# A change to a kernel

A Trainium2 kernel in raw Bass. Each change is traced through the code before it is run; then its result is given, and at the end why.

## The inputs

From the reference program:

~~~python
D_MODEL = 2048
BATCH = 1
SEQ = 256
DEPTH = 1
MEM_LEN = 256
HEAD_DIM = 128
D_MIX = D_MODEL
N_MOBA_HEADS = D_MIX // 2 // HEAD_DIM
MOBA_WIDTH = N_MOBA_HEADS * HEAD_DIM
N_MEM_HEADS = 4
MEM_WIDTH = N_MEM_HEADS * HEAD_DIM
POOL_WIDTH = D_MIX - MOBA_WIDTH - MEM_WIDTH
POOL_WINDOWS = (2, 4, 8, 16)
N_POOL_GROUPS = len(POOL_WINDOWS)
POOL_GROUP_DIM = POOL_WIDTH // N_POOL_GROUPS
MOBA_BLOCK = 256
MOBA_TOPK = 3
QUERY_CHUNK = 32
EPS = 1e-6
IN_SIZES = (MOBA_WIDTH, MOBA_WIDTH, MOBA_WIDTH, MOBA_WIDTH,
            POOL_WIDTH, POOL_WIDTH,
            MEM_WIDTH, MEM_WIDTH)
D_IN = sum(IN_SIZES)
IN_OFFSETS = [int(o) for o in np.cumsum(IN_SIZES)[:-1]]
kernel_name = "hybrid_moba_pool_memory_layer"
_drawn_inputs = setup_inputs
def setup_inputs(seed: int = 0) -> dict:
    key = jax.random.key(seed)
    ks = jax.random.split(key, 11)
    f32 = jnp.float32
    x = jax.random.normal(ks[0], (BATCH, SEQ, D_MODEL), f32)
    mem = jax.random.normal(ks[1], (BATCH, MEM_LEN, D_MODEL), f32)
    norm_g = 1.0 + 0.02 * jax.random.normal(ks[2], (DEPTH, D_MODEL), f32)
    mem_norm_g = 1.0 + 0.02 * jax.random.normal(ks[3], (DEPTH, D_MODEL), f32)
    w_in = jax.random.normal(ks[4], (DEPTH, D_MODEL, D_IN), f32) * D_MODEL ** -0.5
    w_mem_kv = jax.random.normal(ks[5], (DEPTH, D_MODEL, 2 * MEM_WIDTH), f32) * D_MODEL ** -0.5
    w_pool = jax.random.normal(ks[6], (DEPTH, N_POOL_GROUPS, POOL_GROUP_DIM, POOL_GROUP_DIM), f32) * POOL_GROUP_DIM ** -0.5
    pool_scale = 1.0 + 0.1 * jax.random.normal(ks[7], (DEPTH, POOL_WIDTH), f32)
    w_out = jax.random.normal(ks[8], (DEPTH, D_MIX, D_MODEL), f32) * D_MIX ** -0.5
    final_norm_g = 1.0 + 0.02 * jax.random.normal(ks[9], (D_MODEL,), f32)
    return {"x": x, "mem": mem, "norm_g": norm_g, "mem_norm_g": mem_norm_g,
            "w_in": w_in, "w_mem_kv": w_mem_kv, "w_pool": w_pool,
            "pool_scale": pool_scale, "w_out": w_out, "final_norm_g": final_norm_g}
def setup_inputs(seed=0):
    import zlib
    import numpy as np
    out = dict(_drawn_inputs(seed))
    spreads = {}
    factors = {'norm_g': 7.001, 'mem_norm_g': 8.0, 'final_norm_g': 2.789}
    for name, (base, spread) in spreads.items():
        noise = np.random.default_rng([zlib.crc32(name.encode()), seed]).standard_normal(out[name].shape)
        drawn = base * np.exp(spread * noise) if base else spread * noise
        out[name] = __import__('jax').numpy.asarray(drawn.astype(out[name].dtype))
    for name, factor in factors.items():
        out[name] = (out[name] * factor).astype(out[name].dtype)
    return out
~~~

## The kernel

This version passes the check below. Parts that the changes do not touch are left out, as marked.

~~~python
from contextlib import ExitStack
import concourse.bass as bass
from concourse import mybir
F32 = mybir.dt.float32
F32R = mybir.dt.float32r
ALU = mybir.AluOpType
ACT = mybir.ActivationFunctionType
AX = mybir.AxisListType
P = 128
D = 2048
S = 256
M = 256
HD = 128
KT = D // P
COLS = 512
NF = COLS // P
TH = S // P
EPS = 1e-6
SCALE = HD ** -0.5
WINDOWS = (2, 4, 8, 16)
PAD = WINDOWS[-1] // 2
MASKED = -3.0e35
TPP = 2
PPG = KT // TPP
MC = TPP * P
RAW = 8
HALVED = 3
MEM_CHUNKS = (1, 2, 4, 8, 12)
SPLIT = 4
(MK, MV, Q0, Q1, K0, K1, V0, V1, GA0, GA1, U, GP, QM, GM, OUT0) = range(15)
GROUPS = OUT0 + D // COLS
LAST = GROUPS - 1
PIECES = GROUPS * PPG
TOKENS_ON_ROWS = (MV, V0, V1)
CAUSAL_JOBS = {V1: 0, GA0: 1}
MEM_JOB = GM
JOBS = (V1, GA0, GM)
FACTOR = {Q0: SCALE, Q1: SCALE, QM: SCALE, GA0: 0.5, GA1: 0.5, GP: 0.5, GM: 0.5}
BRANCHES = (V1, GA0, GP, GM)
SQUARE_STEPS = {16: (0,), 17: (1,), 18: (2,), 19: (3,), 24: (4,), 25: (5,), 26: (6,), 27: (7,)}
X_FIRST = PPG + 2
X_GAIN, POOL_SCALE = 0, KT
X_MEAN, X_SPREAD = 20, 22
GATES = (GA0, GA1, GP, GM)
def build(nc, x, mem, x_t, mem_head, columns, w_in, w_mem_kv, w_pool, w_out, final_g, out):
    with ExitStack() as ctx:
        def sb(name, shape, dt=F32, stack=ctx):
            return stack.enter_context(nc.sbuf_tensor(name, shape, dt))
        def sem(name):
            return ctx.enter_context(nc.semaphore(name))
        w_raw = sb("w_raw", [P, RAW, TPP, COLS])
        w_hi = sb("w_hi", [P, SPLIT, TPP, COLS], F32R)
# ... lines 53 to 58 left out
        mem_raw = sb("mem_raw", [P, KT + KT * S], F32, early)
# ... lines 60 to 64 left out
        memT = sb("memT", [P, KT, 2, S], F32R, early)
# ... lines 66 to 91 left out
        squares = sb("squares", [P, D // 2], F32, early)
        end_scaled = sb("end_scaled", [P, TH, COLS], F32, early)
        early.close()
        probs_end = sb("probs_end", [P, 2 * NF, 2 * S])
# ... lines 96 to 109 left out
        rsum = sb("rsum", [P, NF, 2])
        ssq_in = sb("ssq_in", [P, 2, TH, 2])
        ms_in = sb("ms_in", [P, 2, TH])
        rstd_in = sb("rstd_in", [P, 2, TH])
        ssq = sb("ssq", [P, TH, D // COLS])
        sst = sb("sst", [P, TH])
        ms = sb("ms", [P, TH])
        rstd = sb("rstd", [P, TH])
        power = sb("power", [P, 2])
        ps = ctx.enter_context(nc.psum_tensor("ps", [P, 8, 512], F32))
        landed = [sem(f"landed{i}") for i in range(RAW)]
        first_landed = [sem(f"first_landed{i}") for i in range(HALVED)]
        cols_landed = sem("cols_landed")
        mem_first_landed = sem("mem_first_landed")
        wp_landed = sem("wp_landed")
        mem_landed = [sem(f"mem_landed{i}") for i in range(len(MEM_CHUNKS))]
        x_landed = [sem(f"x_landed{i}") for i in range(PPG)]
        rows_landed = [sem(f"rows_landed{i}") for i in range(2 * TH)]
        fg_landed = sem("fg_landed")
        res_landed = sem("res_landed")
        hi_done = sem("hi_done")
        lo_done = sem("lo_done")
        piece_used = sem("piece_used")
        consts_ready = sem("consts_ready")
        ones_ready = sem("ones_ready")
        pool_self = sem("pool_self")
        first_hi = sem("first_hi")
        first_lo = sem("first_lo")
        squared = sem("squared")
        ms_ready = sem("ms_ready")
        rstd_ready = sem("rstd_ready")
        table_loaded = sem("table_loaded")
        diag_ready = sem("diag_ready")
        spread = sem("spread")
        spread_read = sem("spread_read")
        mk_scaled = sem("mk_scaled")
        mem_hi = sem("mem_hi")
        mem_lo = sem("mem_lo")
        x_hi = sem("x_hi")
        x_lo = sem("x_lo")
        mv_scaled = sem("mv_scaled")
        part_b_ready = sem("part_b_ready")
        evacuated = sem("evacuated")
        scores_ready = sem("scores_ready")
        max_ready = sem("max_ready")
        exp_done = sem("exp_done")
        probs_ready = sem("probs_ready")
        probs_turned = sem("probs_turned")
        probsT_ready = sem("probsT_ready")
        pv_done = sem("pv_done")
# ... lines 160 to 180 left out
        kv_dram, in_dram, out_w_dram = w_mem_kv, w_in, w_out
# ... lines 182 to 184 left out
        def mem_columns(i):
            return slice(KT + MEM_CHUNKS[i] * S, KT + (*MEM_CHUNKS, KT)[i + 1] * S)
        def mem_t(kt):
            return mem_raw[:, KT + kt * S:KT + (kt + 1) * S]
        def bank0(g):
            return 4 * (g % 2)
        def halves_of(n):
            if LAST * PPG <= n < LAST * PPG + SPLIT:
                return w_end[:, n % SPLIT, 0], w_end[:, n % SPLIT, 1]
            return w_hi[:, n % SPLIT], w_lo[:, n % SPLIT]
        def pieces_to_split(n):
            ahead = n - (LAST * PPG - SPLIT)
            if ahead < 0:
                return range(n + SPLIT, n + SPLIT + 1)
            return range(min(n + SPLIT + ahead, PIECES), min(n + SPLIT + ahead + 2, PIECES))
        block = ctx.enter_context(nc.Block())
        @block.sync
        def _(sp):
            def mem_slices(i):
                sp.dma_start(mem_raw[:, mem_columns(i)], mem_head[:, mem_columns(i)]).then_inc(mem_landed[i], 16)
            def first_half(a):
                sp.dma_start(w_raw[:, a, 0], kv_dram[0, a, :, 0]).then_inc(first_landed[a], 16)
            def second_half(a):
                sp.dma_start(w_raw[:, a, 1], kv_dram[0, a, :, 1]).then_inc(landed[a], 16)
            sp.dma_start(mem_raw[:, 0:KT + S], mem_head[:, 0:KT + S]).then_inc(mem_first_landed, 16)
            second_half(0)
            mem_slices(1)
# ... lines 212 to 216 left out
            for a in range(HALVED, PPG):
                if TPP * a in MEM_CHUNKS:
                    mem_slices(MEM_CHUNKS.index(TPP * a))
                sp.dma_start(w_raw[:, a], kv_dram[0, a]).then_inc(landed[a], 16)
            sp.dma_start(cols[:, :], columns).then_inc(cols_landed, 16)
            for a in range(PPG):
                sp.wait_ge(lo_done, a + 1)
                sp.dma_start(w_raw[:, a], kv_dram[1, a]).then_inc(landed[a], 16)
                sp.dma_start(x_t_raw[:, TPP * a:TPP * (a + 1)], x_t[:, TPP * a:TPP * (a + 1)]
                             ).then_inc(x_landed[a], 16)
# ... lines 227 to 237 left out
            for h in range(TH):
# ... lines 239 to 242 left out
                sp.wait_ge(finished_act, h + 1)
                sp.dma_start(out_dram[h, :, D - COLS:], end_scaled[:, h]).then_inc(stored, 16)
            sp.wait_ge(stored, 16 * 4 * TH)
        @block.gpsimd
        def _(pool):
            pool.memset(ones[:, :], 1.0).then_inc(ones_ready, 1)
            pool.memset(ident[:, :], 0.0).then_inc(pool_self, 1)
            pool.memset(mask[:, :], 0.0).then_inc(pool_self, 1)
            pool.memset(power[:, :], -0.5).then_inc(consts_ready, 1)
            pool.wait_ge(pool_self, 2)
            pool.affine_select(out=ident[:, :], in_=ident[:, :], compare_op=ALU.not_equal, fill=1.0, base=0,
                               pattern=[[-1, P]], channel_multiplier=1).then_inc(consts_ready, 1)
            pool.affine_select(out=mask[:, :], in_=mask[:, :], compare_op=ALU.is_ge, fill=MASKED, base=0,
                               pattern=[[-1, P]], channel_multiplier=1).then_inc(consts_ready, 1)
            for t in range(WINDOWS[-1]):
                pool.memset(inv_cnt[:, :, t:t + 1], 1.0 / (t + 1)).then_inc(pool_self, 1)
            pool.wait_ge(pool_self, 2 + WINDOWS[-1])
            for i, w in enumerate(WINDOWS):
                pool.memset(inv_cnt[:, i, w - 1:], 1.0 / w).then_inc(consts_ready, 1)
            for i in range(2):
                pool.wait_ge(ms_ready, i + 1)
                pool.tensor_tensor(rstd_in[:, i], ms_in[:, i], power[:, :], ALU.pow).then_inc(rstd_ready, 1)
            pool.wait_ge(evacuated, MK + 1)
            pool.wait_ge(spread_read, 2)
            pool.tensor_tensor(mkT[:, :, :], mkT[:, :, :], mem_rstd[:, :, :].to_broadcast([P, NF, M]),
                               ALU.mult).then_inc(mk_scaled, 1)
            pool.wait_ge(pv_done, 4)
            for buf in (u_pad, sum_a, sum_b):
                pool.memset(buf[:, :, 0:PAD], 0.0).then_inc(pads_zero, 1)
            for i, g in enumerate(GATES):
                pool.wait_ge(gate_tanh, i + 1)
                pool.wait_ge(att_ready, 2 * (i + 1))
                pool.tensor_tensor(gate[:, :, :], gate[:, :, :], att[:, i % 2], ALU.mult).then_inc(gate_att, 1)
            pool.wait_ge(fg_landed, 16)
            for g in range(OUT0, LAST):
                c = (g - OUT0) * COLS
                pool.wait_ge(sq_done, TH * (g - OUT0 + 1))
                for h in range(TH):
                    pool.tensor_tensor(x_res[:, h, c:c + COLS], x_res[:, h, c:c + COLS], fg[:, c:c + COLS],
                                       ALU.mult).then_inc(weighted, 1)
            for h in range(TH):
                pool.wait_ge(ms2_ready, h + 1)
                pool.tensor_tensor(rstd[:, h:h + 1], ms[:, h:h + 1], power[:, 0:1], ALU.pow).then_inc(rstd2_ready, 1)
        @block.tensor
        def _(pe):
            def spread_rstd(bank):
                for h in range(TH):
                    m = pe.matmul(ps[:, bank, h * P:(h + 1) * P], ones[:, :], diag[:, h], start=True, stop=True)
                m.then_inc(spread, 1)
            def rows_are_features(n, moving):
                hi, lo = halves_of(n)
                g, a = divmod(n, PPG)
                for t in range(TPP):
                    kt = a * TPP + t
                    if n < HALVED and t == 1:
                        pe.wait_ge(mem_lo, kt + 1)
                        pe.wait_ge(lo_done, n + 1)
                    for pair in ((0, 1), (2, 3)):
                        for f in pair:
                            pe.matmul(ps[:, bank0(g) + f, :], hi[:, t, f * P:(f + 1) * P], moving[:, kt],
                                      start=(kt == 0), stop=(kt == KT - 1), skip_group_check=True)
                        for f in pair if kt else ():
                            m = pe.matmul(ps[:, bank0(g) + f, 0:S], lo[:, t, f * P:(f + 1) * P], moving[:, kt, 0],
                                          start=False, stop=(kt == KT - 1), skip_group_check=True)
                    if n == 0 and t == 0:
                        pe.wait_ge(first_lo, 1)
                    if kt == 0:
                        for f in range(NF):
                            pe.matmul(ps[:, bank0(g) + f, 0:S], lo[:, t, f * P:(f + 1) * P], moving[:, kt, 0],
                                      start=False, stop=False, skip_group_check=True)
                m.then_inc(piece_used, 1)
            def rows_are_tokens(n, stationary, halves=range(TH)):
                hi, lo = halves_of(n)
                g, a = divmod(n, PPG)
                for t in range(TPP):
                    kt = a * TPP + t
                    for h in halves:
                        acc = ps[:, bank0(g) + h, :]
                        tok = slice(h * P, (h + 1) * P)
                        pe.matmul(acc, stationary[:, kt, 0, tok], hi[:, t, :], start=(kt == 0), stop=False)
                        pe.matmul(acc, stationary[:, kt, 0, tok], lo[:, t, :], start=False, stop=False)
                        m = pe.matmul(acc, stationary[:, kt, 1, tok], hi[:, t, :], start=False, stop=(kt == KT - 1))
                return m
            def scores(g, pair):
                for f in range(2 * pair, 2 * pair + 2):
                    b = bank0(g + 1) + f
                    if g == MEM_JOB:
                        pe.wait_ge(mk_scaled, 1)
                        for h in range(TH):
                            m = pe.matmul(ps[:, b, h * M:(h + 1) * M], qmT[:, f, h * P:(h + 1) * P], mkT[:, f, :],
                                          start=True, stop=True)
                    else:
                        head = NF * CAUSAL_JOBS[g] + f
                        pe.matmul(ps[:, b, 0:P], qT[:, head, 0:P], kT[:, head, 0:P], start=True, stop=True)
                        m = pe.matmul(ps[:, b, P:P + S], qT[:, head, P:S], kT[:, head, :], start=True, stop=True)
                m.then_inc(scores_ready, 1)
            def turn_probs(g, pair):
                pe.wait_ge(probs_ready, 2 * JOBS.index(g) + pair + 1)
                for f in range(2 * pair, 2 * pair + 2):
                    b = bank0(g + 1) + f
                    if g == MEM_JOB:
                        for h in range(TH):
                            for k in range(TH):
                                m = pe.transpose(ps[:, b, k * S + h * P:k * S + (h + 1) * P],
                                                 probs_end[:, f, h * M + k * P:h * M + (k + 1) * P], ident[:, :])
                    else:
                        for c in range(3):
                            m = pe.transpose(ps[:, b, c * P:(c + 1) * P], probs[:, f, c * P:(c + 1) * P], ident[:, :])
                m.then_inc(probs_turned, 1)
            def weigh_values(g, pair):
# ... lines 353 to 355 left out
                for f in range(2 * pair, 2 * pair + 2):
                    b = bank0(g + 1) + f
                    if g == MEM_JOB:
                        for k in range(TH):
                            m = pe.matmul(ps[:, b, 0:S], mv[:, k, f * HD:(f + 1) * HD],
                                          probs_end[:, NF + f, k * S:(k + 1) * S], start=(k == 0), stop=(k == 1))
                    else:
                        c = (NF * CAUSAL_JOBS[g] + f) * HD
                        pe.matmul(ps[:, b, 0:S], v[:, 0, c:c + HD], probsT[:, f, 0:S], start=True, stop=False)
                        m = pe.matmul(ps[:, b, P:S], v[:, 1, c:c + HD], probsT[:, f, S:S + P],
                                      start=False, stop=True)
                m.then_inc(pv_done, 1)
            def keep_warm(count, bank):
                for i in range(count):
                    pe.matmul(ps[:, bank, 0:P], ones[:, :], ones[:, :], start=True, stop=True)
            pe.wait_ge(ones_ready, 1)
            keep_warm(10, 7)
            for n in range(PIECES):
                g, a = divmod(n, PPG)
                if a == 0 and 2 <= g < OUT0 + 2:
                    pe.wait_ge(evacuated, g - 1)
                if a == 0 and g >= OUT0 + 2:
                    pe.wait_ge(summed, g - 1 - OUT0)
                if a == 0 and g - 1 in BRANCHES:
                    pe.wait_ge(att_ready, 2 * (BRANCHES.index(g - 1) + 1))
                if a == 0 and g == Q1:
                    pe.wait_ge(spread_read, 1)
                if g == MK:
                    pe.wait_ge(mem_lo, TPP * (a + 1) if a >= HALVED else TPP * a + 1)
                if g == Q0:
                    pe.wait_ge(x_lo, a + 1)
                if a == 0 and g == V1:
                    pe.wait_ge(spread_read, 2)
                if g >= OUT0 and a % 2 == 0:
                    pe.wait_ge(y_lo, min(a // 2 + 1, len(GATES)))
                if n == 0:
                    pe.wait_ge(first_hi, 1)
                elif n < HALVED:
                    pe.wait_ge(first_lo, n + 1)
                else:
                    pe.wait_ge(lo_done, n + 1)
                if g == LAST:
                    m = rows_are_tokens(n, yT, range(0, 1))
                    if a == PPG - 1:
                        m.then_inc(half_used, 1)
                elif g >= OUT0:
                    rows_are_tokens(n, yT).then_inc(piece_used, 1)
                elif g in TOKENS_ON_ROWS:
                    rows_are_tokens(n, memT if g == MV else xT).then_inc(piece_used, 1)
                else:
                    rows_are_features(n, memT if g == MK else xT)
                if n == X_SPREAD:
                    pe.wait_ge(diag_ready, 1)
                    spread_rstd(7)
                if g == V0 and a == 2:
                    pe.wait_ge(diag_ready, 2)
                    spread_rstd(3)
                if g in JOBS:
# ... lines 414 to 422 left out
                    if a == 6:
                        weigh_values(g, 1)
                if g == GP and a == 5:
                    pe.wait_ge(wp_landed, 16)
                    pe.wait_ge(pooled_ready, NF)
                    for i in range(NF):
                        m = pe.matmul(ps[:, bank0(g + 1) + i, 0:S], wp[:, i, :], u_pad[:, i, PAD:], start=True, stop=True)
                    m.then_inc(mixed, 1)
            for a in range(PPG):
                m = rows_are_tokens(LAST * PPG + a, yT, range(1, 2))
            m.then_inc(half_used, 1)
        @block.scalar
        def _(act):
            def split_hi(n):
                if SPLIT <= n < LAST * PPG:
                    act.wait_ge(piece_used, n - SPLIT + 1)
                elif n == LAST * PPG:
                    act.wait_ge(piece_used, OUT0 * PPG)
                elif n >= LAST * PPG + SPLIT:
                    act.wait_ge(piece_used, n - 2 * SPLIT + 1)
                act.wait_ge(landed[n % RAW], 16 * (n // RAW + 1))
                act.activation(halves_of(n)[0], w_raw[:, n % RAW], ACT.Copy).then_inc(hi_done, 1)
            def split_first_hi(n, t):
                if t == 0:
                    act.wait_ge(first_landed[n], 16)
                    act.activation(w_hi[:, n, 0], w_raw[:, n, 0], ACT.Copy).then_inc(first_hi, 1)
                else:
                    act.wait_ge(landed[n], 16)
                    act.activation(w_hi[:, n, 1], w_raw[:, n, 1], ACT.Copy).then_inc(hi_done, 1)
            def square_rows(k):
                i, h, c = k // 4, k // 2 % 2, k % 2
                act.wait_ge(rows_landed[k // 2], 16)
                part = rows[:, h, c * D // 2:(c + 1) * D // 2]
                act.activation(part, part, ACT.Square, accum_out=ssq_in[:, i, h, c:c + 1]).then_inc(squared, 1)
            def mem_to_hi(kts):
                for kt in kts:
                    if kt == 0:
                        act.wait_ge(mem_first_landed, 16)
                    elif kt in MEM_CHUNKS:
                        act.wait_ge(mem_landed[MEM_CHUNKS.index(kt)], 16)
                    act.activation(memT[:, kt, 0], mem_t(kt), ACT.Copy,
                                   scale=mem_raw[:, kt:kt + 1]).then_inc(mem_hi, 1)
            def x_to_hi(b):
                act.wait_ge(x_landed[b], 16)
                for kt in (2 * b, 2 * b + 1):
                    m = act.activation(xT[:, kt, 0], x_t_raw[:, kt], ACT.Copy,
                                       scale=cols[:, X_GAIN + kt:X_GAIN + kt + 1])
                m.then_inc(x_hi, 1)
            def exps(g, pair):
                j = 2 * JOBS.index(g) + pair
                act.wait_ge(max_ready, j + 1)
                if j == 0:
                    act.wait_ge(mk_scaled, 1)
                for f in range(2 * pair, 2 * pair + 2):
                    for h in range(TH):
                        c, w = (h * M, M) if g == MEM_JOB else (h * P, P + h * P)
                        dst = probs_end if g == MEM_JOB else probs
                        m = act.activation(dst[:, f, c:c + w], ps[:, bank0(g + 1) + f, c:c + w], ACT.Exp,
                                           scale=rstd_in[:, 0, h:h + 1],
                                           bias=nmax[:, f, h:h + 1], accum_out=sums[:, f, h:h + 1])
                m.then_inc(exp_done, 1)
            def copy_probsT(g, pair):
                j = 2 * JOBS.index(g) + pair
                act.wait_ge(probs_turned, j + 1)
                w = 2 * S if g == MEM_JOB else S + P
                b = bank0(g + 1) + 2 * pair
                dst = probs_end[:, NF + 2 * pair:NF + 2 * pair + 2] if g == MEM_JOB else probsT[:, 2 * pair:2 * pair + 2]
                act.activation(dst[:, :, 0:w], ps[:, b:b + 2, 0:w], ACT.Copy).then_inc(probsT_ready, 1)
            def copy_att(g, pair):
                j = JOBS.index(g)
                act.wait_ge(pv_done, 2 * j + pair + 1)
                if g == MEM_JOB:
                    act.wait_ge(y_ready, 2)
                b = bank0(g + 1) + 2 * pair
                act.activation(att[:, min(j, 1), 2 * pair:2 * pair + 2], ps[:, b:b + 2, 0:S],
                               ACT.Copy).then_inc(att_ready, 1)
            def square_sum(h, c, i):
                if sq_count[0]:
                    act.wait_ge(sq_done, sq_count[0])
                act.activation(squares[:, 0:c.stop - c.start], x_res[:, h, c], ACT.Square, scale=D ** -0.5,
                               accum_out=ssq[:, h, i:i + 1]).then_inc(sq_done, 1)
                sq_count[0] += 1
            sq_count = [0]
            act.dma_start(w_raw[:, 0, 0], kv_dram[0, 0, :, 0]).then_inc(first_landed[0], 16)
            act.dma_start(mem_raw[:, mem_columns(0)], mem_head[:, mem_columns(0)]).then_inc(mem_landed[0], 16)
            act.wait_ge(ones_ready, 1)
            act.activation(nmax[:, 0, 0:1], ones[:, 0:1], ACT.Exp).then_inc(table_loaded, 1)
            for n in range(HALVED):
                for t in range(TPP):
                    mem_to_hi((TPP * n + t,))
                    split_first_hi(n, t)
            for n in range(PIECES):
                g, a = divmod(n, PPG)
                if a == PPG - 1 and g < OUT0 and g not in TOKENS_ON_ROWS:
                    act.wait_ge(piece_used, n + 1)
                    if g >= 1:
                        act.wait_ge(evacuated, g)
                    if g - 1 in GATES:
                        act.wait_ge(y_ready, GATES.index(g - 1) + 1)
                    act.activation(part_b[:, :, :], ps[:, bank0(g):bank0(g) + NF, S:2 * S], ACT.Copy,
                                   scale=FACTOR.get(g, 1.0)).then_inc(part_b_ready, 1)
                if g == MK and a + HALVED < PPG:
                    mem_to_hi((TPP * (a + HALVED), TPP * (a + HALVED) + 1))
                if n == 0:
                    split_hi(3)
# ... lines 528 to 570 left out
                if g - 1 in GATES:
                    i = GATES.index(g - 1)
                    if a == 1:
                        act.wait_ge(y_ready, i + 1)
                        act.activation(yT[:, NF * i:NF * (i + 1), 0], gate[:, :, :], ACT.Copy).then_inc(y_hi, 1)
                if OUT0 <= g < LAST and a == PPG - 1:
                    c = (g - OUT0) * COLS
                    act.wait_ge(summed, g - OUT0 + 1)
                    for h in range(TH):
                        square_sum(h, slice(c, c + COLS), g - OUT0)
            for h in range(TH):
                act.wait_ge(summed, LAST - OUT0 + h + 1)
                square_sum(h, end, LAST - OUT0)
                act.wait_ge(end_weighted, h + 1)
                act.wait_ge(rstd2_ready, h + 1)
                act.activation(end_scaled[:, h], end_scaled[:, h], ACT.Copy, scale=rstd[:, h:h + 1]).then_inc(finished_act, 1)
        @block.vector
        def _(dve):
            steps = [0]
            def settle(ins):
                steps[0] += 1
                ins.then_inc(dve_self, 1)
                dve.wait_ge(dve_self, steps[0])
            def split_lo(n):
                hi, lo = halves_of(n)
                dve.wait_ge(hi_done, n + 1)
                dve.tensor_tensor(lo, w_raw[:, n % RAW], hi.bitcast(F32), ALU.subtract).then_inc(lo_done, 1)
            def mean_square(i):
                dve.wait_ge(squared, 4 * i + 4)
                settle(dve.tensor_reduce(ms_in[:, i], ssq_in[:, i], AX.X, ALU.add))
                dve.tensor_scalar(ms_in[:, i], ms_in[:, i], 1.0 / D, EPS, ALU.mult, ALU.add).then_inc(ms_ready, 1)
            def split_first_lo(n, t):
                if t == 0:
                    dve.wait_ge(first_hi, n + 1)
                    dve.tensor_tensor(w_lo[:, n, 0], w_raw[:, n, 0], w_hi[:, n, 0].bitcast(F32), ALU.subtract
                                      ).then_inc(first_lo, 1)
                else:
                    dve.wait_ge(hi_done, n + 1)
                    dve.tensor_tensor(w_lo[:, n, 1], w_raw[:, n, 1], w_hi[:, n, 1].bitcast(F32), ALU.subtract
                                      ).then_inc(lo_done, 1)
            def mem_to_lo(kts):
                for kt in kts:
                    dve.wait_ge(mem_hi, kt + 1)
                    dve.scalar_tensor_tensor(out=memT[:, kt, 1], in0=mem_t(kt),
                                             scalar=mem_raw[:, kt:kt + 1],
                                             in1=memT[:, kt, 0].bitcast(F32),
                                             op0=ALU.mult, op1=ALU.subtract).then_inc(mem_lo, 1)
            def x_to_lo(b):
                dve.wait_ge(x_hi, b + 1)
                for kt in (2 * b, 2 * b + 1):
                    m = dve.scalar_tensor_tensor(out=xT[:, kt, 1], in0=x_t_raw[:, kt],
                                                 scalar=cols[:, X_GAIN + kt:X_GAIN + kt + 1],
                                                 in1=xT[:, kt, 0].bitcast(F32), op0=ALU.mult, op1=ALU.subtract)
                m.then_inc(x_lo, 1)
            def spread_diag(i):
                dve.wait_ge(rstd_ready, i + 1)
                for h in range(TH):
                    m = dve.tensor_scalar(diag[:, h], ident[:, :], rstd_in[:, i, h:h + 1], None, ALU.mult)
                m.then_inc(diag_ready, 1)
            def evacuate(g):
                if g == MV:
                    dve.tensor_copy(mv[:, :, :], ps[:, bank0(g):bank0(g) + TH, :]).then_inc(evacuated, 1)
                    return
                if g in TOKENS_ON_ROWS:
                    dst = {V0: v[:, :, 0:COLS], V1: v[:, :, COLS:]}[g]
                    for h in range(TH):
                        m = dve.tensor_scalar(dst[:, h], ps[:, bank0(g) + h, :], rstd_in[:, 0, h:h + 1], None, ALU.mult)
                    m.then_inc(evacuated, 1)
                    return
                dst = {MK: mkT, QM: qmT, Q0: qT[:, 0:NF], Q1: qT[:, NF:], K0: kT[:, 0:NF], K1: kT[:, NF:],
                       U: u_pad[:, :, PAD:]}.get(g, gate)
                dve.wait_ge(part_b_ready, sum(i not in TOKENS_ON_ROWS for i in range(g + 1)))
                if g in GATES and g != GA0:
                    dve.wait_ge(y_lo, GATES.index(g))
                hi_part = ps[:, bank0(g):bank0(g) + NF, 0:S]
# ... lines 646 to 651 left out
            def scale_max(own):
                dve.tensor_tensor(nmax[:, own, :], nmax[:, own, :], rstd_in[:, 0:1, :].to_broadcast([P, 2, TH]),
                                  ALU.mult).then_inc(max_ready, 1)
            def mask_and_max(g, pair):
                j = 2 * JOBS.index(g) + pair
# ... lines 657 to 667 left out
                dve.tensor_reduce(nmax[:, own, 0:1], ps[:, b:b + 2, 0:P], AX.X, ALU.max, negate=True)
                settle(dve.tensor_reduce(nmax[:, own, 1:2], ps[:, b:b + 2, P:P + S], AX.X, ALU.max, negate=True))
                scale_max(own)
            def normalise(g, pair):
                j = 2 * JOBS.index(g) + pair
                dve.wait_ge(exp_done, j + 1)
                own = slice(2 * pair, 2 * pair + 2)
                settle(dve.reciprocal(rsum[:, own, :], sums[:, own, :]))
                for h in range(TH):
                    c, w = (h * M, M) if g == MEM_JOB else (h * P, P + h * P)
                    part = (probs_end if g == MEM_JOB else probs)[:, own, c:c + w]
                    m = dve.tensor_tensor(part, part, rsum[:, own, h:h + 1].to_broadcast([P, 2, w]), ALU.mult)
                m.then_inc(probs_ready, 1)
            def pool_windows():
                dve.wait_ge(evacuated, U + 1)
                dve.wait_ge(pads_zero, 3)
                dve.wait_ge(consts_ready, 3 + NF)
                src = u_pad
                for i in range(NF):
                    dst, sh = (sum_a, sum_b)[i % 2], 1 << i
                    settle(dve.tensor_tensor(dst[:, i:, PAD:], src[:, i:, PAD:], src[:, i:, PAD - sh:PAD - sh + S],
                                             ALU.add))
                    src = dst
                for i, w in enumerate(WINDOWS):
                    total = (sum_a, sum_b)[i % 2]
                    first = slice(PAD, PAD + WINDOWS[-1])
                    rest = slice(PAD + WINDOWS[-1], PAD + S)
                    settle(dve.tensor_tensor(total[:, i, first], total[:, i, first], inv_cnt[:, i, :], ALU.mult))
                    settle(dve.tensor_tensor(u_pad[:, i, first], total[:, i, first], u_pad[:, i, first], ALU.subtract))
                    dve.scalar_tensor_tensor(out=u_pad[:, i, rest], in0=total[:, i, rest], scalar=1.0 / w,
                                             in1=u_pad[:, i, rest], op0=ALU.mult, op1=ALU.subtract
                                             ).then_inc(pooled_ready, 1)
            dve.wait_ge(table_loaded, 1)
            dve.wait_ge(consts_ready, 3)
            for n in range(HALVED):
                for t in range(TPP):
                    mem_to_lo((TPP * n + t,))
                    split_first_lo(n, t)
            for n in range(PIECES):
                g, a = divmod(n, PPG)
                if a == PPG - 1 and g < OUT0:
                    dve.wait_ge(piece_used, n + 1)
                    evacuate(g)
                if g == MK and a + HALVED < PPG:
                    mem_to_lo((TPP * (a + HALVED), TPP * (a + HALVED) + 1))
                if n == X_SPREAD:
                    dve.wait_ge(spread, 1)
                    dve.tensor_copy(x_rstd[:, 0, :], ps[:, 7, 0:S]).then_inc(spread_read, 1)
                    dve.wait_ge(spread_read, 1)
                if n == 0:
                    split_lo(3)
# ... lines 719 to 729 left out
                if n == 31:
                    dve.wait_ge(spread, 1)
                    spread_diag(1)
                if g == V0 and a == 4:
                    dve.wait_ge(spread, 2)
                    dve.tensor_copy(mem_rstd[:, 0, :], ps[:, 3, 0:M]).then_inc(spread_read, 1)
                    for h in range(TH):
                        m = dve.tensor_scalar(mv[:, h], mv[:, h], rstd_in[:, 1, h:h + 1], None, ALU.mult)
                    m.then_inc(mv_scaled, 1)
                if g in JOBS:
# ... lines 740 to 748 left out
                if g - 1 in GATES:
                    i = GATES.index(g - 1)
                    if a == 1:
                        dve.wait_ge(gate_att, i + 1)
                        dve.scalar_tensor_tensor(out=gate[:, :, :], in0=part_b[:, :, :], scalar=1.0, in1=gate[:, :, :],
                                                 op0=ALU.add, op1=ALU.mult).then_inc(y_ready, 1)
                    if a == 2:
                        dve.wait_ge(y_hi, i + 1)
# ... lines 757 to 759 left out
                if OUT0 <= g < LAST and a == PPG - 1:
# ... lines 761 to 764 left out
                    dve.tensor_tensor(x_res[:, :, c:c + COLS], ps[:, bank0(g):bank0(g) + TH, :],
                                      x_res[:, :, c:c + COLS], ALU.add).then_inc(summed, 1)
            dve.wait_ge(sq_done, TH * (LAST - OUT0))
            settle(dve.tensor_reduce(sst[:, :], ssq[:, :, 0:LAST - OUT0], AX.X, ALU.add))
            settle(dve.tensor_scalar(sst[:, :], sst[:, :], EPS, None, ALU.add))
            for h in range(TH):
                dve.wait_ge(half_used, h + 1)
                dve.tensor_tensor(x_res[:, h, end], ps[:, bank0(LAST) + h, :], x_res[:, h, end], ALU.add).then_inc(summed, 1)
                dve.wait_ge(summed, LAST - OUT0 + h + 1)
                dve.wait_ge(fg_landed, 16)
                dve.tensor_tensor(end_scaled[:, h], x_res[:, h, end], fg[:, end], ALU.mult).then_inc(end_weighted, 1)
                dve.wait_ge(sq_done, TH * (LAST - OUT0) + h + 1)
                dve.tensor_tensor(ms[:, h:h + 1], sst[:, h:h + 1], ssq[:, h, LAST - OUT0:], ALU.add).then_inc(ms2_ready, 1)
                dve.wait_ge(rstd2_ready, h + 1)
                dve.wait_ge(weighted, TH * (LAST - OUT0))
                for c in range(0, D - COLS, COLS):
                    dve.tensor_scalar(x_res[:, h, c:c + COLS], x_res[:, h, c:c + COLS], rstd[:, h:h + 1], None,
                                      ALU.mult).then_inc(finished_dve, 1)
def kernel(**inputs):
    import numpy as _np
# ... lines 785 to 787 left out
    def turned(a):
        return a[0].T.reshape(KT, P, S).transpose(1, 0, 2)
    def pieces(w):
        return w[0].reshape(PPG, TPP, P, -1, COLS).transpose(3, 0, 2, 1, 4)
    def column(a):
        return a[0].reshape(-1, P).T
# ... lines 794 to 807 left out
    for name, a in laid_out.items():
        a = _np.ascontiguousarray(a)
        arrays[f"in_{name}"] = a
        args.append(nc.dram_tensor(f"in_{name}", a.shape, _mybir.dt.from_np(a.dtype), kind="ExternalInput").ap())
    args.append(nc.dram_tensor("out_0", (1, S, D), F32, kind="ExternalOutput").ap())
# ... lines 813 to 816 left out
~~~

## The check

Each version is built for the chip and then run in the instruction-level simulator with its race detector on. The run must end, and the outputs must be finite and agree with the reference within bounds. A version can fail by a data race, a semaphore race, a deadlock, NaN or inf, wrong values, a read of memory that it has not written, or a refusal by the build. The simulator fills memory that was never written with NaN and refuses most reads of bytes that still belong to an earlier tile. The race detector takes semaphore waits and drains, with what follows from them, as order. Queue order serves between TensorE's matmuls and transposes, except in the row-tile case below; on another engine it does not order a compute instruction's write after an earlier compute instruction's read, whatever the distance. It also counts as data races, when nothing orders them, two engines on one PSUM bank and 32-partition quadrant, reads included; two matmuls from different row tiles of one tiling mode into one bank and quadrant; and two Pool instructions in which different Q7 cores both read or both write the same 16 partitions, the cores being counted from each operand's start partition. A wait on an engine's compute instruction covers its earlier compute instructions. Most reads of SBUF or PSUM bytes last written under another tensor's name are refused, padding included.

## Change 1, to the kernel above

~~~diff
--- before.py
+++ after.py
@@ -119,6 +119,8 @@
         ps = ctx.enter_context(nc.psum_tensor("ps", [P, 8, 512], F32))
         landed = [sem(f"landed{i}") for i in range(RAW)]
         first_landed = [sem(f"first_landed{i}") for i in range(HALVED)]
+        quarter_landed = [sem(f"quarter_landed{i}") for i in range(2)]
+        quarter_hi = sem("quarter_hi")
         cols_landed = sem("cols_landed")
         mem_first_landed = sem("mem_first_landed")
         wp_landed = sem("wp_landed")
@@ -289,10 +291,25 @@
                 for h in range(TH):
                     m = pe.matmul(ps[:, bank, h * P:(h + 1) * P], ones[:, :], diag[:, h], start=True, stop=True)
                 m.then_inc(spread, 1)
+            def first_slice():
+                hi, lo = halves_of(0)
+                for f in range(NF):
+                    if f % 2 == 0:
+                        pe.wait_ge(quarter_hi, f // 2 + 1)
+                    pe.matmul(ps[:, bank0(MK) + f, 0:S], hi[:, 0, f * P:(f + 1) * P], memT[:, 0, 0],
+                              start=True, stop=False, skip_group_check=True)
+                pe.wait_ge(mem_lo, 1)
+                for f in range(NF):
+                    pe.matmul(ps[:, bank0(MK) + f, S:], hi[:, 0, f * P:(f + 1) * P], memT[:, 0, 1],
+                              start=False, stop=False, skip_group_check=True)
+                pe.wait_ge(first_lo, 1)
+                for f in range(NF):
+                    pe.matmul(ps[:, bank0(MK) + f, 0:S], lo[:, 0, f * P:(f + 1) * P], memT[:, 0, 0],
+                              start=False, stop=False, skip_group_check=True)
             def rows_are_features(n, moving):
                 hi, lo = halves_of(n)
                 g, a = divmod(n, PPG)
-                for t in range(TPP):
+                for t in range(int(n == 0), TPP):
                     kt = a * TPP + t
                     if n < HALVED and t == 1:
                         pe.wait_ge(mem_lo, kt + 1)
@@ -304,8 +321,6 @@
                         for f in pair if kt else ():
                             m = pe.matmul(ps[:, bank0(g) + f, 0:S], lo[:, t, f * P:(f + 1) * P], moving[:, kt, 0],
                                           start=False, stop=(kt == KT - 1), skip_group_check=True)
-                    if n == 0 and t == 0:
-                        pe.wait_ge(first_lo, 1)
                     if kt == 0:
                         for f in range(NF):
                             pe.matmul(ps[:, bank0(g) + f, 0:S], lo[:, t, f * P:(f + 1) * P], moving[:, kt, 0],
@@ -369,7 +384,9 @@
                 for i in range(count):
                     pe.matmul(ps[:, bank, 0:P], ones[:, :], ones[:, :], start=True, stop=True)
             pe.wait_ge(ones_ready, 1)
-            keep_warm(10, 7)
+            keep_warm(8, 7)
+            pe.wait_ge(mem_hi, 1)
+            first_slice()
             for n in range(PIECES):
                 g, a = divmod(n, PPG)
                 if a == 0 and 2 <= g < OUT0 + 2:
@@ -381,18 +398,17 @@
                 if a == 0 and g == Q1:
                     pe.wait_ge(spread_read, 1)
                 if g == MK:
-                    pe.wait_ge(mem_lo, TPP * (a + 1) if a >= HALVED else TPP * a + 1)
+                    if n:
+                        pe.wait_ge(mem_lo, TPP * (a + 1) if a >= HALVED else TPP * a + 1)
                 if g == Q0:
                     pe.wait_ge(x_lo, a + 1)
                 if a == 0 and g == V1:
                     pe.wait_ge(spread_read, 2)
                 if g >= OUT0 and a % 2 == 0:
                     pe.wait_ge(y_lo, min(a // 2 + 1, len(GATES)))
-                if n == 0:
-                    pe.wait_ge(first_hi, 1)
-                elif n < HALVED:
+                if 0 < n < HALVED:
                     pe.wait_ge(first_lo, n + 1)
-                else:
+                elif n:
                     pe.wait_ge(lo_done, n + 1)
                 if g == LAST:
                     m = rows_are_tokens(n, yT, range(0, 1))
@@ -443,7 +459,12 @@
                 act.wait_ge(landed[n % RAW], 16 * (n // RAW + 1))
                 act.activation(halves_of(n)[0], w_raw[:, n % RAW], ACT.Copy).then_inc(hi_done, 1)
             def split_first_hi(n, t):
-                if t == 0:
+                if n == 0 and t == 0:
+                    for q in range(2):
+                        c = slice(q * COLS // 2, (q + 1) * COLS // 2)
+                        act.wait_ge(quarter_landed[q], 16)
+                        act.activation(w_hi[:, 0, 0, c], w_raw[:, 0, 0, c], ACT.Copy).then_inc(quarter_hi, 1)
+                elif t == 0:
                     act.wait_ge(first_landed[n], 16)
                     act.activation(w_hi[:, n, 0], w_raw[:, n, 0], ACT.Copy).then_inc(first_hi, 1)
                 else:
@@ -456,9 +477,7 @@
                 act.activation(part, part, ACT.Square, accum_out=ssq_in[:, i, h, c:c + 1]).then_inc(squared, 1)
             def mem_to_hi(kts):
                 for kt in kts:
-                    if kt == 0:
-                        act.wait_ge(mem_first_landed, 16)
-                    elif kt in MEM_CHUNKS:
+                    if kt in MEM_CHUNKS:
                         act.wait_ge(mem_landed[MEM_CHUNKS.index(kt)], 16)
                     act.activation(memT[:, kt, 0], mem_t(kt), ACT.Copy,
                                    scale=mem_raw[:, kt:kt + 1]).then_inc(mem_hi, 1)
@@ -503,13 +522,16 @@
                                accum_out=ssq[:, h, i:i + 1]).then_inc(sq_done, 1)
                 sq_count[0] += 1
             sq_count = [0]
-            act.dma_start(w_raw[:, 0, 0], kv_dram[0, 0, :, 0]).then_inc(first_landed[0], 16)
+            for q in range(2):
+                c = slice(q * COLS // 2, (q + 1) * COLS // 2)
+                act.dma_start(w_raw[:, 0, 0, c], kv_dram[0, 0, :, 0, c]).then_inc(quarter_landed[q], 16)
             act.dma_start(mem_raw[:, mem_columns(0)], mem_head[:, mem_columns(0)]).then_inc(mem_landed[0], 16)
             act.wait_ge(ones_ready, 1)
             act.activation(nmax[:, 0, 0:1], ones[:, 0:1], ACT.Exp).then_inc(table_loaded, 1)
             for n in range(HALVED):
                 for t in range(TPP):
-                    mem_to_hi((TPP * n + t,))
+                    if n or t:
+                        mem_to_hi((TPP * n + t,))
                     split_first_hi(n, t)
             for n in range(PIECES):
                 g, a = divmod(n, PPG)
@@ -601,7 +623,10 @@
                 dve.tensor_scalar(ms_in[:, i], ms_in[:, i], 1.0 / D, EPS, ALU.mult, ALU.add).then_inc(ms_ready, 1)
             def split_first_lo(n, t):
                 if t == 0:
-                    dve.wait_ge(first_hi, n + 1)
+                    if n == 0:
+                        dve.wait_ge(quarter_hi, 2)
+                    else:
+                        dve.wait_ge(first_hi, n)
                     dve.tensor_tensor(w_lo[:, n, 0], w_raw[:, n, 0], w_hi[:, n, 0].bitcast(F32), ALU.subtract
                                       ).then_inc(first_lo, 1)
                 else:
@@ -697,12 +722,14 @@
                     dve.scalar_tensor_tensor(out=u_pad[:, i, rest], in0=total[:, i, rest], scalar=1.0 / w,
                                              in1=u_pad[:, i, rest], op0=ALU.mult, op1=ALU.subtract
                                              ).then_inc(pooled_ready, 1)
-            dve.wait_ge(table_loaded, 1)
-            dve.wait_ge(consts_ready, 3)
+            dve.wait_ge(mem_first_landed, 16)
+            dve.tensor_scalar(memT[:, 0, 0], mem_t(0), mem_raw[:, 0:1], None, ALU.mult).then_inc(mem_hi, 1)
             for n in range(HALVED):
                 for t in range(TPP):
                     mem_to_lo((TPP * n + t,))
                     split_first_lo(n, t)
+            dve.wait_ge(table_loaded, 1)
+            dve.wait_ge(consts_ready, 3)
             for n in range(PIECES):
                 g, a = divmod(n, PPG)
                 if a == PPG - 1 and g < OUT0:
~~~

### Trace

1. Hunks in order.
- Semaphores: adds `quarter_landed[0..1]` and `quarter_hi`.
- PE: `first_slice()` takes piece 0, t=0 into banks 0 to 3. `rows_are_features(0)` then starts at t=1, and the inner `first_lo` wait goes.
- PE start: `keep_warm(8, 7)`, then a wait on `mem_hi` 1 and `first_slice()`. The waits on `mem_lo`, `first_hi` and `lo_done` are skipped for n=0.
- ACT: `split_first_hi(0, 0)` becomes two 256-column copies counted on `quarter_hi`.
- ACT: `mem_to_hi` loses `act.wait_ge(mem_first_landed, 16)`, and kt=0 is no longer done there.
- ACT: the first weight DMA becomes two quarter DMAs.
- DVE: `split_first_lo` waits on `quarter_hi` 2 or on `first_hi` n.
- DVE: it waits on `mem_first_landed`, makes `memT[:, 0, 0]` and increments `mem_hi`. The `table_loaded` and `consts_ready` waits move below the first loop.

2. Quarters. q=0 covers columns 0:256 and q=1 covers 256:512. Each DMA has its own semaphore, and ACT waits 16 on it before copying that range. PE waits `quarter_hi` 1 before f=0,1 (columns 0:256) and 2 before f=2,3 (256:512). `quarter_hi` has ACT as its only incrementer, in sequence. DVE waits 2 before it subtracts the whole 512 columns. Closed by `act.wait_ge(quarter_landed[q], 16)` and the two PE waits.

3. Count of `first_hi`. Its increments now come from n=1 and n=2 only, so it reaches 1 and 2. DVE waits `first_hi` n, that is 1 and 2. `first_lo` still goes 1, 2, 3, and PE waits n+1 = 2, 3 for n=1, 2. `hi_done` is still incremented by t=1 of each n, so `lo_done` is 1 after n=0. The counts agree.

4. PSUM in `first_slice`. Does the S: half start correctly with `start=False`? In bank f the first matmul writes 0:256 with `start=True`. The Trainium skill's PSUM page says that this clears the written bits over the whole 2 KiB bank for the quadrants written. The S:512 matmul then finds clear bits and overwrites, and the lo matmul on 0:256 finds set bits and adds. At t=1, kt=1 the start flag is False and both halves add. `m` is set by the pair loop, since kt is 1. The skipped `if kt == 0` block matches the lo products already done. The accumulation is right. `keep_warm` uses bank 7 only.

5. Waits for n=0, t=1. `n < HALVED and t == 1` gives `mem_lo` 2 and `lo_done` 1. `mem_lo` 2 follows DVE's work on slice 1, which itself waits on `mem_hi`. `lo_done` 1 follows `hi_done` 1. `first_slice` reads `memT[:, 0, 1]` after `mem_lo` 1 and `w_lo[:, 0, 0]` after `first_lo` 1. These operands are covered provided `mem_hi` means what it did before.

6. The new DVE operand. `tensor_scalar(memT[:, 0, 0], mem_t(0), mem_raw[:, 0:1], None, ALU.mult)` has an SBUF source, a [P, 1] scalar and an F32R output, all in SBUF. Legal for DVE. Its wait `mem_first_landed` 16 covers columns 0 to 271 of `mem_raw`, since the DMA is `mem_raw[:, 0:KT + S]` with KT=16 and S=256. Closed for DVE.

7. What else did the removed ACT wait cover? Question: which bytes does ACT's `mem_to_hi((1,))` read? Data: `mem_t(1)` is columns 272:528. `mem_columns(0)` is `slice(16 + 1*256, 16 + 2*256)`, the same range. It is waited for through `mem_landed[0]`, since 1 is at index 0 of `MEM_CHUNKS`. Scale: `mem_raw[:, 1:2]`, column 1, which lies in 0:272. Those bytes come only from SP's first DMA, counted on `mem_first_landed`.

8. Is that DMA ordered before ACT's read by any other path? ACT's waits up to there are `ones_ready` 1 (from Pool), `quarter_landed[0]`, `quarter_landed[1]` and `mem_landed[0]`. The last three are DMAs that ACT itself issues. None follows from SP's first DMA. DVE waits for it, but ACT waits for nothing from DVE before this activation. The skill's DMA page says that DMAs are ordered for a kernel only by the completion semaphore, and that nothing orders them across engines. In the old code ACT's kt=0 step waited on `mem_first_landed`, and this covered all later gain columns. So the write of column 1 by SP's DMA and the read by ACT are unordered: a data race, on every schedule. In time the SP DMA is issued first and is small, so the value read is probably correct; the missing order remains.

9. `mem_hi` now has two incrementers. DVE adds 1 for slice 0, and ACT adds 1 for slices 1, 2 and on. ACT reaches slice 1 without waiting for DVE. So `pe.wait_ge(mem_hi, 1)` can be met by ACT's increment before DVE has written `memT[:, 0, 0]`. DVE's own `mem_hi` 1 wait before it reads that slice back can be met the same way. This is a semaphore race as well. It turns on ACT's increment for slice 1, which comes at completion of the activation of step 7, after that activation's unordered read.

10. Moved DVE waits. The first loop touches `memT`, `w_hi`, `w_lo`, `w_raw` and `mem_raw`, not `nmax`, `ident` or `mask`. The waits on `table_loaded` and `consts_ready` still stand before the main loop. No hazard.

11. Deadlock. PE waits on `mem_hi` and `quarter_hi`. DVE's first op needs only SP's DMA, and ACT's quarters need only `ones_ready` from Pool and their own DMAs. No cycle. No tensor grows, and only three semaphores are added.

12. Weighing. Two ordering faults remain. ACT reads gain column 1 with no wait on the DMA that writes it, and `mem_hi` takes increments from unordered engines while PE and DVE wait for 1. Both are certain in the order relation. The unordered read is met at the start of the ACT instruction whose completion makes the second increment. The forecast is a data race first, with a semaphore race as the near alternative.

Verdict before the run: it fails with a data race (chance of passing: 3 in 100).

### Result

The version failed with a data race.

~~~text
RaceCondition: Single-core race (core 0)
READ(mem_raw) without proper synchronization with prior op WRITE(mem_raw) that updates mem_first_landed to 16, but this READ only waited on mem_first_landed >= 0. The prior op is SDMA packets on HWDGE queue of SP (qSPDynamicHW) engines 0,1,2,3,4,5,6,7,8,9,10,11,12,13,14,15 (#0 on engine 0).
Prior Instruction I-52 :  SP DMACopy out=[dt.float32@mem_raw_set:[[4112, 128], [1, 272]]] in=[dt.float32@in_mem_head_set:[[4112, 128], [1, 272]]] queue=qSPDynamicHW mode=Copy oob_is_err=True cce_op=AluOpType.bypass single_packet=False ant_dge_precooked=True  update:S[mem_first_landed]+=16
Current Instruction I-2762 : ACT Activation wait:S[mem_landed0]>=16 out=[dt.float32r@memT_set+512:[[8192, 128], [1, 256]]] in=[dt.float32@mem_raw_set+272:[[4112, 128], [1, 256]], 0, dt.float32@mem_raw_set+1:[[4112, 128], [1, 1]], 0] func=ActivationFunctionType.Copy  update:S[mem_hi]++1
~~~

## Trying a fix

Steps 7 and 8 found it: I-2762, ACT's kt=1 activation, reads gain column `mem_raw_set+1` from SP's I-52, with `mem_first_landed` waited only to 0. Step 9's `mem_hi` fault shares the place. One ACT wait for `mem_hi` 1 orders both the DMA and DVE's increment.

~~~diff
--- before.py
+++ after.py
@@ -478,4 +478,6 @@
             def mem_to_hi(kts):
                 for kt in kts:
+                    if kt == 1:
+                        act.wait_ge(mem_hi, 1)
                     if kt in MEM_CHUNKS:
                         act.wait_ge(mem_landed[MEM_CHUNKS.index(kt)], 16)
~~~

DVE increments `mem_hi` to 1 only after waiting for `mem_first_landed` 16, so ACT's wait inherits the DMA's completion for every gain column in 0:272. ACT's increments now follow DVE's, so the waits for 1 on PE and DVE cannot be met early. DVE's first operation needs only SP's DMA, so no cycle arises and counts stay. The risk is a hidden fault in the quarter copies or in `first_slice`, whose traced counts and PSUM bits agree. Chance of passing: 88 in 100.

The patched version passed the check.

The run confirms that the race is gone and that the check accepts the shared `mem_hi` once ACT's increments follow DVE's; the patched version was not run on a chip. The patch cures both faults. It gives up one overlap: ACT's slice 1 now waits for DVE's slice 0, whose result it does not read. A separate semaphore for DVE's increment, with a direct ACT wait on `mem_first_landed`, would keep that overlap; the waits for slice 0 would move to the new semaphore, and the other `mem_hi` waits would count one less.

## Why change 1 failed

The rule comes from the Trainium skill's DMA page: data has landed only when the full completion count has arrived, and nothing orders DMAs across engines. Before the change, ACT's kt=0 wait on SP's first DMA covered all its later gain reads.

The second fault rests on the rule for counts: where all increments add 1, as here, an increment that a wait did not count is safe only if it is ordered after the wait or after the increments counted. Before the change ACT alone incremented `mem_hi`, in sequence.

A chip could be harmed too: a late DMA would let stale bytes scale slice 1 (not run).

The trace in hindsight. The forecast before the run of change 1 was right, and steps 7 and 8 decided it. The second fault, step 9's two incrementers on `mem_hi`, was not reported in that run, but it stood in the code. The failing run stopped at the race and left the remaining doubts open; the patched version keeps the first-slice PSUM order and the quarter copies and passed, though no run tested either alone.

To carry over. When a change moves the first step of a loop to another engine, list every operand that the remaining steps read, scale columns included, and check that the engine that still runs those steps has a wait that covers the DMA bringing each one, directly or through another engine's semaphore. Check also, for a semaphore now incremented by both engines, that each increment a wait does not count is ordered after that wait or after the increments it counts.
